# A change to a kernel

A Trainium2 kernel in raw Bass. Each change is traced through the code before it is run; then its result is given, and at the end why.

## The inputs

From the reference program:

~~~python
D_MODEL = 1024
BATCH = 1
SEQ = 1024
DEPTH = 1
A_HEADS = 4
A_HEAD_DIM = 64
A_WIDTH = A_HEADS * A_HEAD_DIM
A_DECAY_LORA = 64
A_ICL_LORA = 64
A_GATE_LORA = 128
A_LN_EPS = 64e-5
B_HEADS = 4
B_HEAD_DIM = 64
B_WIDTH = B_HEADS * B_HEAD_DIM
B_CONV = 4
B_CHUNK = 128
C_Q_HEADS = 8
C_KV_HEADS = 2
C_HEAD_DIM = 64
C_WIDTH = C_Q_HEADS * C_HEAD_DIM
C_KV_WIDTH = C_KV_HEADS * C_HEAD_DIM
WINDOW = 128
C_BLOCK = 128
N_BRANCH = 3
N_GROUPS = 4
EXPERTS_PER_GROUP = 8
N_EXPERTS = N_GROUPS * EXPERTS_PER_GROUP
TOP_K = 2
D_EXPERT = 512
MOE_BLOCK = 128
EPS = 1e-6
ADA_GATE_INIT = 0.5
A_SIZES = (A_WIDTH, A_WIDTH, A_WIDTH, A_DECAY_LORA, A_ICL_LORA, A_GATE_LORA)
A_SHIFT_WIDTH = sum(A_SIZES)
REST_SIZES = (B_WIDTH, B_WIDTH, B_WIDTH, B_WIDTH, B_HEADS, B_HEADS,
              C_WIDTH, C_KV_WIDTH, C_KV_WIDTH, N_BRANCH * D_MODEL)
N_IN = A_SHIFT_WIDTH + sum(REST_SIZES)
kernel_name = 'hybrid_rwkv7_mlstm_swa_hmoe_block'
~~~

The reference program's inputs, by name, type and shape:

~~~text
x: float32 [1, 1024, 1024]
c: float32 [1, 1024]
w_ada: float32 [1, 1024, 6144]
b_ada: float32 [1, 6144]
norm1_g: float32 [1, 1024]
norm2_g: float32 [1, 1024]
w_in: float32 [1, 1024, 5896]
mu_a: float32 [1, 1024]
w0_a: float32 [1, 256]
w2_a: float32 [1, 64, 256]
a0_a: float32 [1, 256]
a2_a: float32 [1, 64, 256]
g2_a: float32 [1, 128, 256]
kk_a: float32 [1, 256]
ka_a: float32 [1, 256]
rk_a: float32 [1, 4, 64]
lnx_g_a: float32 [1, 256]
lnx_b_a: float32 [1, 256]
conv_w_b: float32 [1, 4, 512]
conv_b_b: float32 [1, 512]
bi_b: float32 [1, 4]
bf_b: float32 [1, 4]
hn_g_b: float32 [1, 4, 64]
qn_g_c: float32 [1, 64]
kn_g_c: float32 [1, 64]
sink_c: float32 [1, 8]
w_br_a: float32 [1, 256, 1024]
w_br_b: float32 [1, 256, 1024]
w_br_c: float32 [1, 512, 1024]
w_out: float32 [1, 1024, 1024]
w_rg: float32 [1, 1024, 4]
b_rg: float32 [1, 4]
w_re: float32 [1, 1024, 32]
b_re: float32 [1, 32]
w_e_in: float32 [1, 32, 1024, 1024]
w_e_out: float32 [1, 32, 512, 1024]
~~~

## The kernel

This version passes the check below. Parts that the changes do not touch are left out, as marked.

~~~python
import concourse.bass as bass
from concourse import mybir
from contextlib import ExitStack
T, D = 1024, 1024
P = 128
NT, KT = T // P, D // P
H, N = 4, 64
CH = 8
NG, NE, TOPK, DE = 4, 32, 2, 512
CAP = 96
NX = (T * TOPK - 1) // CAP
NB = NE + NX
NBP = 56
QT = 32
EPS, A_EPS = 1e-6, 64e-5
KAPPA = 0.6065306597126334
BIG = 1e30
def hybrid_block(nc, I, out, dram):
# ... lines 19 to 25 stand in the diff
        PS = [ctx.enter_context(nc.psum_tensor(f"bank{i}", [P, 512], f32))[:, :] for i in range(8)]
        sems = {}
        def sem(name):
            if name not in sems:
                sems[name] = ctx.enter_context(nc.semaphore(name))
            return sems[name]
        def view(off, *dims):
            n = 1
            for d in dims:
                n *= d
            v = SB[:, off:off + n]
            if len(dims) == 2:
                v = v.rearrange("p (a b) -> p a b", a=dims[0])
            if len(dims) == 3:
                v = v.rearrange("p (a b c) -> p a b c", a=dims[0], b=dims[1])
            return v
        G_AX, G_LF, G_Z, G_D, G_MR, G_ARGS, B_CLEARED = range(1, 8)
        G_F, G_ZT, G_ZM, G_MT = range(1, 5)
        F_B, F_A = 2 * NT, 4 * NT
# ... lines 45 to 54 left out
        HT = view(8192, KT, T)
        PA = view(16384, 8, T)
        ADA = [view(16384, 8, 512), view(20480, 8, 512)]
        ADA_W = [ADA[0], ADA[1], view(24576, 8, 512), RING[1]]
        QK = view(24576, 4, T)
        VO = view(28672, NT, 512)
        XP = [view(28672 + 2048 * i, 2, D) for i in range(4)]
        XB = [XP[t // 2][:, t % 2] for t in range(NT)]
        QC = view(32768, 4, T)
        KC = view(36864, 9 * P)
        VC = view(38016, 9, 2, 65)
        TMP0 = 39296
        CS = view(TMP0, 2, 9, 129)
        KK = view(TMP0 + 2322, 2, T)
        BA = view(TMP0 + 4370, 2, T)
        TMP1 = TMP0 + 6418
        RAW = [view(TMP1, 1028), view(TMP1 + 1028, 1028)]
        at = [TMP1 + 2056]
        def small(*dims):
# ... lines 74 to 78 left out
            assert at[0] <= 52992, at[0]
# ... lines 80 to 91 left out
        wr = small(KT, 36)
# ... lines 93 to 102 left out
        vrow = view(TMP0 + 1024, P)
# ... lines 104 to 111 left out
        ada_r = [view(TMP0 + 5416, 512), view(TMP0 + 4096, 512)]
        acc = small(512)
        acc3 = RAW[1][:, 512:1024]
        c_sc = view(TMP0, 8, 2 * P)
        c_pT = view(TMP0 + 2048, 16, P)
        c_q = view(TMP0 + 4096, 4, P)
        c_y = view(TMP0 + 4608, 8, N)
        c_mx, c_nm, c_es, c_dn = (view(TMP0 + 5120 + 8 * i, 8) for i in range(4))
        c_k = view(TMP0 + 5160, 2 * P)
        c_sq = view(TMP0, T)
        c_rs = [view(TMP0 + 1024, 512), view(TMP0 + 1536, 512)]
        b0 = [TMP0 + 5416]
        def btmp(*dims):
# ... lines 125 to 129 left out
            assert b0[0] <= TMP1
# ... lines 131 to 136 left out
        b0[0] = TMP0
# ... lines 138 to 142 left out
        assert b0[0] <= TMP0 + 5416
# ... lines 144 to 146 left out
        m_sg = [view(2816, 512), view(3328, 512)]
        ga_o = view(4096, T)
        mp, m_t = view(4096, T), view(5120, 512)
        WA = view(5632, 2, D)
        a0_ = [28672]
        def atmp(*dims):
# ... lines 153 to 157 left out
            if 36864 < a0_[0] < TMP0 < a0_[0] + n:
# ... lines 159 to 161 left out
            assert a0_[0] <= TMP0 and (a0_[0] <= 28672 or n + a0_[0] > 28672)
# ... lines 163 to 169 left out
        halves = (slice(0, N), slice(N, P))
        a_ar, a_bk = atmp(2, 2, P), atmp(2, 2, P)
        a_v, a_rk = atmp(2, P), view(TMP1, 2, P)
        a_sg = view(TMP1 + 256, P)
        a_wr = view(TMP1 + 384, 2, P)
        a_e = view(TMP1 + 640, 2, 129)
        a_ei = view(TMP1 + 898, 2, P)
        a_qs = view(TMP1 + 1154, 2, N)
        a_st = view(TMP1 + 1282, 2, N)
        a_gs = view(TMP1 + 1410, 2, N)
        a_nb, a_g = view(TMP1 + 1538, 2), view(TMP1 + 1540, 2)
        a_pb = view(TMP1 + 1542, 2)
        a_y = view(TMP1 + 1544, H, N)
        a_t4, a_m4, a_bon = view(TMP1 + 1800, H), view(TMP1 + 1804, H), view(TMP1 + 1808, H)
        a_y2 = acc[:, 0:256].rearrange("p (h n) -> p h n", h=H)
# ... lines 185 to 208 stand in the diff
        r_m1, r_m2 = rtmp(NT, NE), rtmp(NT, NE)
        r_em, r_t = rtmp(NT, NE), rtmp(NT, NE)
        r_nx, r_cum, r_ov, r_io = (rtmp(NE) for _ in range(4))
# ... lines 212 to 224 left out
        WE = [[view(12288 * s + 4096 * j, 4, 1024) for j in range(3)] for s in range(2)]
        e_xs = [view(24576, D), view(25600, D)]
        e_xT = [view(26624, KT, CAP), view(27648, KT, CAP)]
# ... lines 228 to 234 stand in the diff
            return ap.unsqueeze(2).to_broadcast([ap.shape[0], ap.shape[1], n])
        def mm(o, l, r, start=True, stop=True):
            return nc.tensor.matmul(o, l, r, start=start, stop=stop)
        V, A, G, E = nc.vector, nc.scalar, nc.gpsimd, nc.tensor
        TT, TS, STT = V.tensor_tensor, V.tensor_scalar, V.scalar_tensor_tensor
        w_in = I["w_in"][0].rearrange("(k p) n -> p k n", p=P)
        w_ada = I["w_ada"][0].rearrange("(k p) n -> p k n", p=P)
        w_out = I["w_out"][0].rearrange("(k p) n -> p k n", p=P)
# ... lines 243 to 245 left out
        x_t = I["x"][0].rearrange("(t p) n -> t p n", p=P)
        out_t = out[0].rearrange("(t p) n -> t p n", p=P)
        x1_t = x1_d.rearrange("(t p) n -> t p n", p=P)
        xn_t = xn_d.rearrange("(t p) n -> t p n", p=P)
        ys_b = yslot_d.rearrange("(b p) n -> b p n", p=CAP)
# ... lines 251 to 281 left out
        m_in = [(sem("wide_in0"), 80), (sem("wide_in1"), 80), (s_slot[0], slot_target[2]), (s_slot[1], slot_target[3])]
# ... lines 283 to 294 left out
        def _(sp):
            for i in range(4):
                sp.dma_start(XP[i], x_t[2 * i:2 * i + 2].rearrange("t p n -> p t n")).then_inc(sem(f"rows_in{i}"), 16)
            sp.wait_ge(sem("vecs_in"), 16 * len(vec_rows))
            def ada(i):
# ... lines 300 to 303 left out
                dst = ADA_W[i] if i < 4 else ADA[i % 2]
                loaded = s_slot[1] if i == 3 else sem("wide_in2") if i == 2 else sem(f"wide_in{i % 2}")
                sp.dma_start(dst, w_ada[:, :, 512 * i:512 * i + 512]).then_inc(loaded, 16)
            def weights(r):
# ... lines 308 to 311 left out
                for dst, src in slot_loads(r):
                    sp.dma_start(dst, src).then_inc(s_slot[r % 2], 16)
# ... lines 314 to 316 left out
            for dst, src in smalls:
                sp.dma_start(dst, src).then_inc(sem("small_in"), 16)
# ... lines 319 to 327 left out
            def columns(dst, o, c):
                sp.dma_start(dst, w_in[:, :, ds(o + P * c, P)]).then_inc(sem("fill_w"), 16)
# ... lines 330 to 332 left out
            sp.dma_start(WA, w_bra).then_inc(sem("merge_w"), 16)
            with sp.Fori(1, NT) as c:
                sp.wait_ge(sem("fill"), 2 * c)
                columns(FW, 0, c)
            sp.wait_ge(sem("fill"), F_B)
            columns(FW, OFF_G, 0)
            def first_gate(c):
                sp.wait_ge(sem("ga_out"), 2 * c)
                sp.dma_start(ga_d[ds(c - 1, 1)].rearrange("o p n -> (o p) n"), ga_o).then_inc(sem("part_st"), 16)
            with sp.Fori(1, NT) as c:
                sp.wait_ge(sem("fill"), F_B + 2 * c)
                columns(FW, OFF_G, c)
                first_gate(c)
            def weights_c(c):
                columns(FW, OFF_G + 2 * D, c)
                for a in range(2):
                    sp.dma_start(FWC[64 * a:64 * a + 64], w_brc[a, :, :, ds(P * c, P)]).then_inc(sem("fill_w"), 16)
            def weights_b(c):
                sp.dma_start(FWB, w_in[:, :, ds(OFF_G + D + P * c, P)]).then_inc(sem("fill_wb"), 16)
                sp.dma_start(FBB, w_brb[:, :, ds(P * c, P)]).then_inc(sem("fill_wb"), 16)
            sp.wait_ge(sem("fill"), F_A)
# ... lines 354 to 399 stand in the diff
                sp.wait_ge(sem("win_used"), e - 1)
                w_in_half(e, s, 1)
# ... lines 402 to 414 stand in the diff
                for s in range(2):
                    next_weights(2 * i + s, s, True)
            sp.wait_ge(sem("y"), 2 * (NE - 2))
            w_out_of(NE - 1, 1)
# ... lines 419 to 424 left out
            with sp.If(n_extra > 0):
                with sp.Fori(0, NX) as j:
                    with sp.If(n_extra > j):
                        e = sp.value_load(i_ex[0:1, ds(j, 1)], min_val=0, max_val=NE - 1)
                        sp.wait_ge(sem("extra_go"), j + 1)
                        for k in range(2):
                            sp.dma_start(WE[1][k], I["w_e_in"][0, ds(e, 1), 512 * k:512 * k + 512, :]
                                         .rearrange("a (k p) n -> p (a k) n", p=P)).then_inc(sem("extra_w"), 16)
                        sp.dma_start(WE[1][2], I["w_e_out"][0, ds(e, 1)]
# ... lines 434 to 439 left out
        def _(pool):
# ... lines 441 to 447 left out
            G.affine_select(out=ident, in_=ident, compare_op=ALU.not_equal, fill=1.0, base=0,
                            pattern=[[-1, P]], channel_multiplier=1).then_inc(sem("setup_pool"), 1)
            link(G.memset(msk, 1.0))
            for k, op in ((0, ALU.is_gt), (1, ALU.is_ge)):
                link(G.affine_select(out=msk[:, k, :], in_=msk[:, k, :], compare_op=op, fill=0.0, base=0,
                                pattern=[[1, P]], channel_multiplier=-1))
                link(G.affine_select(out=msk[:, k + 2, :], in_=msk[:, k + 2, :], compare_op=op, fill=0.0, base=0,
# ... lines 455 to 459 left out
            for a in range(2):
                link(G.memset(blk1[64 * a:64 * a + 64, 64 * a:64 * a + 64], 1.0))
                link(G.memset(hd2[64 * a:64 * a + 64, a:a + 1], 1.0))
                link(G.affine_select(out=id64[64 * a:64 * a + 64, :], in_=id64[64 * a:64 * a + 64, :], compare_op=ALU.not_equal,
                                fill=1.0, base=0, pattern=[[-1, N]], channel_multiplier=1))
            for q in range(7):
# ... lines 466 to 469 left out
                link(G.affine_select(out=v, in_=v, compare_op=ALU.is_ge, fill=0.0, base=0,
                                     pattern=[[-2 * n, m], [0, n]], channel_multiplier=1))
                link(G.affine_select(out=v, in_=v, compare_op=ALU.is_gt, fill=0.0, base=n,
# ... lines 473 to 475 left out
            link(G.affine_select(out=dist, in_=dist, compare_op=ALU.is_ge, fill=BIG, base=P,
                                 pattern=[[0, 2], [-1, 2 * P]], channel_multiplier=1))
            link(G.affine_select(out=dist, in_=dist, compare_op=ALU.is_gt, fill=BIG, base=0,
# ... lines 479 to 492 left out
            def attn(c, first=False):
                if not first:
                    pool.wait_ge(sem("c_scores"), c)
                G.tensor_copy(c_k, KC[:, ds(P * c, 2 * P)])
# ... lines 497 to 503 left out
            def mlstm(c, first=False):
# ... lines 505 to 508 left out
                G.tensor_copy(b_v[:, :, 0:64], VO[:, ds(c, 1), 0:256].rearrange("p o (h n) -> p (o h) n", h=H))\
                    .then_inc(sem("mix_staged"), 1)
                pool.wait_ge(sem("b_exp"), c + 1)
                G.tensor_tensor(b_e, b_e, U.unsqueeze(1).to_broadcast([P, H, P]), ALU.mult).then_inc(sem("b_masked"), 1)
# ... lines 513 to 518 stand in the diff
                if not first:
                    pool.wait_ge(sem("a_tr"), c)
                G.tensor_copy(a_v, PA[:, 4:6, ts(c, P)]).then_inc(sem("mix_staged"), 1)
                pool.wait_ge(sem("a_sm"), 4 * c + 4)
                if not first:
                    pool.wait_ge(sem("a_A1"), 7 * c)
                    pool.wait_ge(sem("a_Tt"), 7 * c)
                for q in range(6):
# ... lines 527 to 542 stand in the diff
                .then_inc(sem("setup_pool"), 1)
            pool.wait_ge(sem("setup_pool"), R_IOTA)
            G.iota(r_iP, pattern=[[1, P]], base=0, channel_multiplier=0, allow_small_or_imprecise_dtypes=True)\
                .then_inc(sem("setup_pool"), 1)
            pool.wait_ge(sem("o_mm"), 16)
# ... lines 548 to 552 left out
            def gather(e, s, wait):
                G.tensor_copy(i_ix[s], i_tab[:, ds(e, 1)]).then_inc(sem("ix_set"), 1)
# ... lines 555 to 558 left out
                pool.indirect_dma_start(out=e_xs[s][0:CAP], out_offset=None, in_=xn_d,
                                        in_offset=bass.IndirectOffsetOnAxis(ap=i_ix[s][0:CAP], axis=0),
                                        bounds_check=T - 1, oob_is_err=False)\
# ... lines 562 to 570 left out
            with pool.If(n_extra > 0):
                with pool.Fori(0, NX) as j:
                    with pool.If(n_extra > j):
                        pool.wait_ge(sem("extra_go"), j + 1)
                        G.tensor_copy(i_ix[2], i_tab[:, ds(NE + j, 1)]).then_inc(sem("ix_set"), 1)
                        pool.wait_ge(sem("ix_set"), NE + 1 + j)
                        pool.sem_inc(sem("gather_go"), 1)
                        pool.indirect_dma_start(out=e_xs[1][0:CAP], out_offset=None, in_=xn_d,
                                                in_offset=bass.IndirectOffsetOnAxis(ap=i_ix[2][0:CAP], axis=0),
                                                bounds_check=T - 1, oob_is_err=False)\
# ... lines 581 to 587 left out
            for t in range(NT):
                if t >= 4:
                    pool.wait_ge(sem("f_sum"), t - 3)
                for k, ix in enumerate((i_s1, i_s2)):
                    pool.indirect_dma_start(out=f_y[t % 4][k], out_offset=None, in_=yslot_d,
# ... lines 593 to 595 left out
        def _(pe):
# ... lines 597 to 599 left out
            def ada_row(i):
                pe.wait_ge(sem(f"wide_in{i}"), 16)
                for k in range(KT):
                    ins = mm(PS[7 - i][0:1, :], cond[:, k:k + 1], ADA_W[i][:, k, :], k == 0, k == KT - 1)
# ... lines 604 to 620 left out
            def x_transposes(t):
                pe.wait_ge(sem("x_norm"), t + 1)
# ... lines 623 to 625 left out
                for k in range(KT):
# ... lines 627 to 648 left out
            def group(width, operands, ready=None):
# ... lines 650 to 652 left out
                for k in range(KT):
# ... lines 654 to 656 left out
                    ins = mm(b[:, 0:width], l, r, k == 0, k == KT - 1)
# ... lines 658 to 713 left out
            def attn_fill(c, first, j0, j1):
                for j in range(j0, j1):
# ... lines 716 to 721 left out
                    if k == 7:
                        ins.then_inc(sem("fill"), 1)
# ... lines 724 to 756 left out
            def fill(c, first, j0, j1):
                for j in range(j0, j1):
# ... lines 759 to 764 left out
                    if k == 7:
                        ins.then_inc(sem("fill"), 1)
# ... lines 767 to 806 left out
            for p in range(2):
                for half in range(2):
                    hs = slice(512 * half, 512 * half + 512)
# ... lines 810 to 812 left out
                    mm(PS[2 * (q % 2) + 1], w2a2[64:128, ts(p, P)], PA[64:128, 6, hs]).then_inc(sem("a_lora"), 1)
# ... lines 814 to 820 left out
            def side(c, first, j0, j1):
                for n, k, n_of in fill_sums[j0:j1]:
                    hs, third = slice(512 * (n % 2), 512 * (n % 2) + 512), n < 2
                    if k == 0:
# ... lines 825 to 828 left out
                        if n or not first:
                            pe.wait_ge(sem("m_sg"), 4 * c + n)
                    if k == 8 and (n or not first):
                        pe.wait_ge(sem("m_prod"), 4 * c + n)
                    if k < 8:
                        ins = mm(PS[6], (FW if third else FWB)[:, k, :], HT[:, k, hs], k == 0, k == 7)
                    else:
                        w, y = (FWC, YT[4:8]) if third else (FBB, YT[2:4])
                        ins = mm(PS[7], w[:, k - 8, :], y[k - 8][:, hs], k == 8, k == n_of - 1)
                    if k == 7 or k == n_of - 1:
                        ins.then_inc(sem("fill"), 1)
            def tmix(c, first=False):
# ... lines 841 to 893 left out
                pe.wait_ge(sem("a_sg"), c + 1)
                for p in range(2):
                    mm(PS[0][:, ds(256 + 2 * p, 2)], a_rk[:, p, :], hd2)
                mm(PS[1][:, 256:512], a_sg, g2s).then_inc(sem("a_gb"), 1)
# ... lines 898 to 904 left out
                for h in range(H):
                    a, p = h % 2, h // 2
                    rows = slice(64 * a, 64 * a + 64)
                    mm(PS[3][rows, ts(p, P)], a_WU[:, h, 0:N], a_sm[:, h, 1, :])
                    ins = mm(PS[4][rows, ts(p, N)], a_WU[:, h, 0:N], a_tok[:, 0, ts(h, N)])
                for h in range(H):
                    a, p = h % 2, h // 2
                    rows = slice(64 * a, 64 * a + 64)
                    mm(PS[5][rows, ds(256 + 64 * p, N)], a_tok[:, 1, ts(h, N)], a_tok[:, 2, ts(h, N)], True, False)
                    ins = mm(PS[5][rows, ds(256 + 64 * p, N)], a_tok[:, 0, ts(h, N)], a_WU[:, h, N:P], False, True)
# ... lines 915 to 923 left out
                for h in range(H):
                    a, p = h % 2, h // 2
                    rows = slice(64 * a, 64 * a + 64)
# ... lines 927 to 932 left out
                    ins = E.transpose(PS[0][:, ts(p, P)], a_y[:, 2 * p:2 * p + 2, :].rearrange("p a n -> p (a n)"), ident)
                ins.then_inc(sem("mix_yT"), 1)
                pe.wait_ge(sem("mix_done"), 2 * NT + c + 1)
# ... lines 936 to 954 stand in the diff
                pe.wait_ge(sem("xT_a"), HT_A + t + 1)
                pe.wait_ge(sem("xT_v"), HT_V + t + 1)
                if t:
                    pe.wait_ge(sem("r_lg"), t)
                for k in range(KT):
# ... lines 960 to 970 stand in the diff
            router(NT - 1)
            pe.wait_ge(sem("router_dve"), R_MS)
            members = r_t.rearrange("p t e -> p (t e)")
# ... lines 974 to 981 left out
            def xT(e, s):
                for k in range(KT):
# ... lines 984 to 995 left out
            def hT():
                for q in range(3):
                    E.transpose(PS[2][:, ts(q, CAP)], e_h[0:CAP, q, :], ident[0:CAP, 0:CAP])
                for t in range(3):
                    ins = E.transpose(PS[2][:, ds(3 * CAP + QT * t, QT)], e_h[CAP:P, t, :], ident[CAP:P, CAP:P])
# ... lines 1001 to 1081 left out
        def _(act):
# ... lines 1083 to 1087 left out
            for dst, src in vec_rows:
                act.dma_start(dst, src).then_inc(sem("vecs_in"), 16)
            def squares(t):
                act.wait_ge(sem(f"rows_in{t // 2}"), 16)
# ... lines 1092 to 1098 left out
            A.activation(ss[:, 0:4], ss[:, 0:4], ACT.Sqrt, scale=1.0 / D, bias=EPS).then_inc(sem("x_ss"), 1)
# ... lines 1100 to 1103 left out
            A.activation(ss[:, 4:8], ss[:, 4:8], ACT.Sqrt, scale=1.0 / D, bias=EPS).then_inc(sem("x_ss"), 1)
# ... lines 1105 to 1133 left out
            def c_tile(dst, i):
# ... lines 1135 to 1139 left out
                for half in range(2):
                    act.wait_ge(sem("proj_out"), g[0] - 1 + half)
                    A.activation(c_sq[:, ts(half, 512)], dst[:, ts(half, 512)], ACT.Square).then_inc(sem("c_sq"), 1)
            def row(n):
# ... lines 1144 to 1148 left out
                act.dma_start(gates_d[n // 2:n // 2 + 1, ts(n % 2, 512)], rowb[0:1, :]).then_inc(sem("row_out"), 16)
# ... lines 1150 to 1160 left out
            for i in range(4):
                if i >= 2:
                    act.wait_ge(sem("b_conv"), i - 1)
                for half in range(2):
                    b = bank()
                    done(A.activation(RAW[i % 2][:, ds(3 + 512 * half, 512)], b, ACT.Copy))
# ... lines 1167 to 1172 left out
            for t in range(NT):
                b = bank()
                A.activation(VO[:, t, 256:512], b[:, 256:512], ACT.Sigmoid)
# ... lines 1176 to 1203 left out
            def mlstm(c, first=False):
# ... lines 1205 to 1212 left out
                if not first:
                    act.wait_ge(sem("part_st"), 16 * c)
                act.wait_ge(sem("fill"), F_B + 2 * c + 1)
                A.activation(ga_o[:, 0:512], PS[5], ACT.Copy).then_inc(sem("ga_out"), 1)
                root(b_ms, c + 1)
                act.wait_ge(sem("fill"), F_B + 2 * c + 2)
# ... lines 1219 to 1226 left out
            A.activation(PA[0:64, 6], PA[0:64, 6], ACT.Tanh).then_inc(sem("setup_act"), 1)
            q = 0
            for p in range(2):
                for half in range(2):
                    hs = slice(512 * half, 512 * half + 512)
                    act.wait_ge(sem("a_lora"), q + 1)
                    A.activation(KK[:, p, hs], PS[2 * (q % 2)], ACT.Sigmoid, bias=w0c[:, p:p + 1]).then_inc(sem("a_sig"), 1)
                    A.activation(BA[:, p, hs], PS[2 * (q % 2) + 1], ACT.Sigmoid, bias=a0c[:, p:p + 1]).then_inc(sem("a_sig"), 1)
                    q += 1
            A.activation(PA[:, 7], PA[:, 7], ACT.Sigmoid).then_inc(sem("setup_act"), 1)
            for q in range(4):
                act.wait_ge(sem("a_kk"), q // 2 + 1)
                A.activation(k_sq[q], KK[:, q // 2, ts(q % 2, 512)], ACT.Square).then_inc(sem("a_sq"), 1)
# ... lines 1240 to 1246 left out
            def gate(c, n, first=False):
                act.wait_ge(sem("fill"), F_A + 8 * c + 2 * n + 1)
                if n >= 2 or not first:
                    act.wait_ge(sem("m_prod"), 4 * c + n - 1)
                A.activation(m_sg[n % 2], PS[6], ACT.Sigmoid).then_inc(sem("m_sg"), 1)
            def tmix(c, first=False):
                act.wait_ge(sem("a_nb"), c + 1)
                for p in range(2):
                    A.activation(a_e[:, p, :], CS[:, p, ds(c, 1), :].rearrange("p o n -> p (o n)"), ACT.Exp,
                                 scale=-KAPPA, bias=a_nb[:, p:p + 1])
                    A.activation(a_ei[:, p, :], CS[:, p, ds(c, 1), 1:129].rearrange("p o n -> p (o n)"), ACT.Exp,
                                 scale=KAPPA, bias=a_pb[:, p:p + 1])
                A.activation(a_g, a_sgt, ACT.Exp, scale=-KAPPA).then_inc(sem("a_e"), 1)
                A.activation(a_sg, PA[:, 7, ts(c, P)], ACT.Copy).then_inc(sem("a_sg"), 1)
# ... lines 1261 to 1265 left out
                for q in range(1, 7):
                    act.wait_ge(sem("a_A1"), 7 * c + q + 1)
                    b = slice(0, P) if q < 6 else halves[1]
# ... lines 1269 to 1278 left out
                act.wait_ge(sem("mix_yT"), 2 * NT + c + 1)
                A.activation(PA[:, 0:2, ts(c, P)], PS[0][:, 0:256].rearrange("p (a n) -> p a n", a=2), ACT.Copy)\
                    .then_inc(sem("mix_done"), 1)
# ... lines 1282 to 1290 stand in the diff
                if t:
                    act.wait_ge(sem("o_ss"), t)
                link(A.activation(o_sq, o_x[t % 2], ACT.Square, accum_out=ss[:, t:t + 1]))
                A.activation(ss[:, t:t + 1], ss[:, t:t + 1], ACT.Sqrt, scale=1.0 / D, bias=EPS).then_inc(sem("o_ss"), 1)
                act.wait_ge(sem("x_norm"), NT + t + 1)
# ... lines 1296 to 1304 left out
            def xT_out(e, s):
                act.wait_ge(sem("xs_used"), e + 1)
                for k in range(KT):
# ... lines 1308 to 1320 left out
            def store_rows(b, y, stored):
                rows = ys_b[ds(b, 1)].rearrange("o p n -> (o p) n")
                act.dma_start(rows[0:CAP, 0:768], y[0:CAP, :]).then_inc(stored, 16)
                act.dma_start(rows[0:CAP, 768:D].rearrange("(t p) n -> p t n", p=QT),
                              y[CAP:P, :].rearrange("p (t n) -> p t n", t=3)).then_inc(stored, 16)
            def store(e, s):
                act.wait_ge(sem("y_out"), 2 * e + 2)
                store_rows(e, e_y[s], sem(f"y_st{s}"))
# ... lines 1329 to 1355 left out
            with act.If(n_extra > 0):
                with act.Fori(0, NX) as j:
                    with act.If(n_extra > j):
# ... lines 1359 to 1362 left out
                        store_rows(NE + j, e_y[0], sem("y_stx"))
# ... lines 1364 to 1375 left out
        def _(dve):
# ... lines 1377 to 1398 left out
            def norms(n):
                dve.wait_ge(sem("x_ss"), n + 1)
                link(V.reciprocal(rstd[:, 4 * n:4 * n + 4], ss[:, 4 * n:4 * n + 4]))
                for t in range(4 * n, 4 * n + 4):
                    TS(XB[t], XB[t], rstd[:, t:t + 1], None, ALU.mult).then_inc(sem("x_norm"), 1)
            def x_out(t):
                dve.wait_ge(sem("x_used"), t + 1)
                V.tensor_copy(HT[:, 4:8, ts(t, P)], PS[2 * (t % 2) + 1].rearrange("p (k n) -> p k n", k=4))\
# ... lines 1407 to 1444 left out
            def c_norm(i):
                dst = QC[:, i] if i < 4 else KC[:, P:]
# ... lines 1447 to 1506 left out
            def attn(c, row):
# ... lines 1508 to 1519 left out
                dve.wait_ge(sem("fill"), 2 * c + 1)
# ... lines 1521 to 1533 left out
                dve.wait_ge(sem("fill"), 2 * c + 2)
                V.tensor_copy(RAW[0][:, 515:1027], PS[1]).then_inc(sem("pa_out"), 1)
                dve.wait_ge(sem("pa_out"), 2 * c + 2)
                pa = PA[:, ds(c, 1), :].rearrange("p o n -> p (o n)")
                lk(TT(pa, RAW[0][:, 2:2 + T], RAW[0][:, 3:3 + T], ALU.subtract))
                STT(pa, pa, mu[:, ds(c, 1)], RAW[0][:, 3:3 + T], ALU.mult, ALU.add).then_inc(sem("a_shift"), 1)
# ... lines 1540 to 1549 left out
            def mlstm(c):
# ... lines 1551 to 1556 left out
                for h in range(H):
                    ins = TS(b_e[:, h, :], PS[0][:, ts(h, P)], g_Z[:, ds(4 * c + h, 1)], 0.0, ALU.subtract, ALU.max)
# ... lines 1559 to 1570 left out
                for h in range(H):
                    a, p = h % 2, h // 2
                    rows = slice(64 * a, 64 * a + 64)
                    ins = STT(b_st[rows, p, :], b_st[rows, p, :], g_dec[rows, ds(4 * c + h, 1)], PS[7][rows, ds(65 * p, 65)],
# ... lines 1575 to 1588 left out
                TT(b_hh, b_hh, VO[:, ds(c, 1), 256:512].rearrange("p o (h n) -> p (o h) n", h=H), ALU.mult).then_inc(sem("mix_y"), 1)
# ... lines 1590 to 1596 left out
            for p in range(2):
                for c in range(NT):
                    ins = V.tensor_tensor_scan(out=CS[:, p, c, 1:129], data0=ones, data1=KK[:, p, ts(c, P)], initial=0.0,
                                               op0=ALU.mult, op1=ALU.add)
                link(ins)
                TS(KK[:, p], PA[:, 2 + p], kkc[:, p:p + 1], None, ALU.mult).then_inc(sem("a_kk"), 1)
# ... lines 1603 to 1605 left out
            for q in range(4):
                p, hs = q // 2, slice(512 * (q % 2), 512 * (q % 2) + 512)
                link(TS(tmp, BA[:, p, hs], kac[:, p:p + 1], kac1[:, p:p + 1], ALU.mult, ALU.add))
                link(TT(PA[:, 2 + p, hs], PA[:, 2 + p, hs], tmp, ALU.mult))
                dve.wait_ge(sem("a_ss"), q + 1)
                TS(k_rn[p][:, hs], PS[4 + q], 1e-24, None, ALU.max).then_inc(sem("root_asked"), 1)
            for p in range(2):
                dve.wait_ge(sem("root_done"), ROOT_KK + 2 * p + 2)
                link(TT(KK[:, p], KK[:, p], k_rn[p], ALU.mult))
                TT(BA[:, p], BA[:, p], KK[:, p], ALU.mult).then_inc(sem("a_kkn"), 1)
# ... lines 1616 to 1618 left out
            dve.wait_ge(sem("a_prep"), 1)
            chain0 = chain[0]
            def gated(c, n, first=False):
# ... lines 1622 to 1628 stand in the diff
                TT(dst, m_sg[n % 2], PS[7], ALU.mult).then_inc(sem("m_prod"), 1)
            def tmix(c, first=False):
                lk = body_link(15, c, begin=chain0)
                mid = CS[:, :, ds(c, 1), 64].rearrange("p a o -> p (a o)")
                TS(a_pb, mid, -KAPPA, None, ALU.mult)
                TS(a_nb, mid, KAPPA, None, ALU.mult)
                lk(TT(a_sgt, CS[:, :, ds(c, 1), 128].rearrange("p a o -> p (a o)"), mid, ALU.subtract))
                TT(a_sgt, a_sgt, CS[:, :, ds(c + 1, 1), 64].rearrange("p a o -> p (a o)"), ALU.add).then_inc(sem("a_nb"), 1)
                cs = ts(c, P)
                for p in range(2):
                    ins = STT(a_rk[:, p, :], PA[:, p, cs], rkc[:, p:p + 1], PA[:, 2 + p, cs], ALU.mult, ALU.mult)
                ins.then_inc(sem("a_rk"), 1)
                dve.wait_ge(sem("a_e"), c + 1)
                STT(a_ar[:, :, 0, :], KK[:, :, cs], -1.0, a_e[:, :, 0:128], ALU.mult, ALU.mult)
                TT(a_ar[:, :, 1, :], PA[:, 0:2, cs], a_e[:, :, 1:129], ALU.mult)
                TT(a_bk[:, :, 0, :], BA[:, :, cs], a_ei, ALU.mult)
                TT(a_bk[:, :, 1, :], PA[:, 2:4, cs], a_ei, ALU.mult).then_inc(sem("a_abkr"), 1)
# ... lines 1646 to 1676 left out
                for p in range(2):
                    ins = TS(a_gs[:, p, :], PS[5][:, ds(256 + 64 * p, N)], a_g[:, p:p + 1], None, ALU.mult)
# ... lines 1679 to 1681 left out
                for h in range(H):
                    a, p = h % 2, h // 2
                    rows = slice(64 * a, 64 * a + 64)
# ... lines 1685 to 1708 left out
                assert lk.n[0] == 15, lk.n
            tmix(0, True)
            with dve.Fori(1, NT) as c:
                tmix(c)
            chain[0] += 15 * NT
# ... lines 1714 to 1722 stand in the diff
            TT(gt2, gt2, gt2b, ALU.add)
            def router(t):
                dve.wait_ge(sem("x_used"), NT + t + 1)
# ... lines 1726 to 1729 left out
                TT(r_lg[:, t, :], PS[6][:, 0:36], br, ALU.add).then_inc(sem("r_lg"), 1)
            for t in range(NT):
                if t >= 2:
                    dve.wait_ge(sem(f"xn_st{t % 2}"), 16 * (t // 2))
                for j in range(2):
                    dve.wait_ge(sem("o_mm"), 2 * t + j + 1)
                    TT(o_n[t % 2][:, ts(j, 512)], PS[2 * (t % 2) + j], gt1[:, ts(j, 512)], ALU.mult).then_inc(sem("o_out"), 1)
                dve.wait_ge(sem("o_out"), 2 * t + 2)
                dve.wait_ge(sem(f"rows_in{t % 2}"), 16 + 16 * (t // 2) + 16)
                TT(o_x[t % 2], o_x[t % 2], o_n[t % 2], ALU.add).then_inc(sem("o_x1"), 1)
                dve.wait_ge(sem("o_ss"), t + 1)
                r = rstd[:, t:t + 1]
                link(V.reciprocal(r, ss[:, t:t + 1]))
                TS(o_n[t % 2], o_x[t % 2], r, None, ALU.mult).then_inc(sem("x_norm"), 1)
# ... lines 1744 to 1747 left out
            dve.wait_ge(sem("r_lg"), NT)
# ... lines 1749 to 1751 left out
            gl = r_lg[:, :, 0:4]
# ... lines 1753 to 1761 left out
            for g in range(NG):
                ins = STT(em4[:, :, g, :], bc(r_g4[2][:, :, g], 8), -BIG, r_lg[:, :, 4 + 8 * g:12 + 8 * g], ALU.mult, ALU.add)
# ... lines 1764 to 1783 left out
            for t in range(NT):
                link(TT(r_pre[:, t + 1], r_pre[:, t], PS[6][:, ds(64 + NE * t, NE)], ALU.add))
# ... lines 1786 to 1788 left out
            for m in range(2, (T - 1) // CAP + 1):
# ... lines 1790 to 1796 left out
            link(TS(r_tok, r_tok, float(-T), None, ALU.add))
# ... lines 1798 to 1804 left out
            for m in range(2, (T - 1) // CAP + 1):
# ... lines 1806 to 1824 left out
            TS(i_tab, PS[7][:, 256:256 + NBP], float(T), None, ALU.add).then_inc(sem("router_dve"), 1)
# ... lines 1826 to 1830 left out
            def y_out(e, s, wait):
                for u in range(2):
# ... lines 1833 to 1835 left out
                    cols = slice(512 * u, 512 * u + (512, 256)[u])
                    TT(e_y[s][:, cols], PS[5 + u][:, 0:(512, 256)[u]], gt2[:, cols], ALU.mult).then_inc(sem("y_out"), 1)
# ... lines 1838 to 1867 left out
def kernel(**inputs):
# ... lines 1869 to 1872 left out
    arrays, I = {}, {}
    for name, a in inputs.items():
        a = np.ascontiguousarray(a)
        arrays[f"in_{name}"] = a
        I[name] = nc.dram_tensor(f"in_{name}", a.shape, mybir.dt.from_np(a.dtype), kind="ExternalInput").ap()
    f32, i32 = mybir.dt.float32, mybir.dt.int32
    out = nc.dram_tensor("out_0", (1, T, D), f32, kind="ExternalOutput").ap()
# ... lines 1880 to 1886 stand in the diff
~~~

## The check

Each version is built for the chip and then run in the instruction-level simulator with its race detector on. The run must end, and the outputs must be finite and agree with the reference within bounds. A version can fail by a data race, a semaphore race, a deadlock, NaN or inf, wrong values, a read of memory that it has not written, or a refusal by the build. The simulator fills memory that was never written with NaN and refuses most reads of bytes that still belong to an earlier tile.

## Change 1, to the kernel above

~~~diff
--- before.py
+++ after.py
@@ -19,7 +19,7 @@
     f32, i32 = mybir.dt.float32, mybir.dt.int32
     ALU, ACT, AX = mybir.AluOpType, mybir.ActivationFunctionType, mybir.AxisListType.X
     ds, ts = bass.ds, bass.ts
-    x1_d, xn_d, yslot_d, gates_d, ga_d, mp_d = dram
+    x1_d, xn_d, yslot_d, gates_d, ga_d = dram
     ctx = ExitStack()
     with ctx:
         SB = ctx.enter_context(nc.sbuf_tensor("arena", [P, 52992], f32))[:, :]
@@ -185,24 +185,24 @@
         a_sgt = view(TMP1 + 1812, 2)
         k_sq = [view(30720, 512), view(31232, 512), RAW[0][:, 0:512], RAW[1][:, 0:512]]
         k_rn = [view(31744, T), view(36864, T)]
-        MT = [HT[:, c] for c in range(8)]
-        GA = [view(TMP0 + T * c, T) for c in range(6)] + [view(26624, T), view(27648, T)]
+        GA = [HT[:, c] for c in range(KT)]
+        MP = [PA[:, 2 + t] for t in range(6)] + [KK[:, 0], KK[:, 1]]
         YT = [PA[:, 0], PA[:, 1], QK[:, 0], QK[:, 1], QC[:, 0], QC[:, 1], QC[:, 2], QC[:, 3]]
-        WO = [view(22528, 8, 512), view(18432, 8, 512)]
+        WO = [view(32768, 8, 512), view(24576, 8, 512)]
         o_x = [view(28672 + 1024 * i, D) for i in range(2)]
         o_n = [view(30720 + 1024 * i, D) for i in range(2)]
         gt1, gtb = view(36864, D), view(37888, D)
         o_hT = view(TMP0 + 1024, KT, P)
-        o_sq = view(TMP0 + 2048, D)
-        r_lg = view(TMP0 + 3072, NT, 36)
-        r0_ = [TMP0 + 3072 + 288]
+        o_sq = view(TMP0, D)
+        r_lg = view(TMP0 + 4370, NT, 36)
+        r0_ = [TMP0 + 4370 + 288]
         def rtmp(*dims):
             n = 1
             for d in dims:
                 n *= d
             v = view(r0_[0], *dims)
             r0_[0] += n
-            assert r0_[0] <= TMP1 + 2056
+            assert r0_[0] <= TMP1 + 1056
             return v
         r_8 = [rtmp(NT) for _ in range(10)]
         r_g4 = [rtmp(NT, NG) for _ in range(3)]
@@ -228,7 +228,7 @@
         e_h, e_hT, e_g = view(32768, 3, P), view(33280, 4, CAP), view(33792, 3, P)
         e_y = [view(34304, 768), view(35328, 768)]
         E_GU = [PS[3], PS[4], PS[7]]
-        gt2, gt2b = view(38912, 768), e_y[1]
+        gt2, gt2b = view(38912, 384 * 2), view(TMP1 + 1056, 768)
         f_x = [view(1024 * t, D) for t in range(NT)]
         f_y = [[view(12288 + 2048 * i, D), view(12288 + 2048 * i + 1024, D)] for i in range(4)]
         def bc(ap, n):
@@ -354,46 +354,47 @@
             weights_c(0)
             weights_b(0)
             first_gate(NT)
-            def part(c):
-                sp.wait_ge(sem("m_added"), 2 * c)
-                sp.dma_start(mp_d[ds(c - 1, 1)].rearrange("o p n -> (o p) n"), mp).then_inc(sem("part_st"), 16)
             with sp.Fori(1, NT) as c:
                 sp.wait_ge(sem("fill"), F_A + 8 * c - 4)
                 weights_c(c)
                 sp.wait_ge(sem("fill"), F_A + 8 * c)
                 weights_b(c)
-                part(c)
-            part(NT)
+            sp.wait_ge(sem("fill"), F_A + 8 * NT - 4)
+            sp.dma_start(WO[0], w_out[:, :, 0:512]).then_inc(sem("merge_w"), 16)
+            sp.wait_ge(sem("fill"), F_A + 8 * NT - 1)
+            sp.wait_ge(sem("part_st"), 16 * NT)
+            for i in range(4):
+                sp.dma_start(HT[:, 2 * i:2 * i + 2], ga_d[2 * i:2 * i + 2].rearrange("c p n -> p c n")).then_inc(m_in[i][0], 16)
             sp.wait_ge(sem("mix_done"), 3 * NT)
-            sp.wait_ge(sem("fill"), F_A + 8 * NT)
-            sp.wait_ge(sem("part_st"), 32 * NT)
-            for c in range(KT):
-                if c >= 4:
-                    sp.wait_ge(sem("m_sg"), 4 * NT + c - 3)
-                sp.dma_start(GA[c], ga_d[c]).then_inc(m_in[c % 4][0], 16)
-                sp.dma_start(MT[c], mp_d[c]).then_inc(m_in[c % 4][0], 16)
-            for j in range(2):
-                sp.dma_start(WO[j], w_out[:, :, 512 * j:512 * j + 512]).then_inc(sem("merge_w"), 16)
+            sp.dma_start(WO[1], w_out[:, :, 512:1024]).then_inc(sem("merge_w"), 16)
             sp.wait_ge(sem("row_out"), 16 * 4)
             sp.dma_start(gt1, gates_d[0:1, :].to_broadcast([P, D])).then_inc(sem("gate_in"), 16)
             sp.dma_start(gtb, I["b_ada"][:, 2 * D:3 * D].to_broadcast([P, D])).then_inc(sem("gate_in"), 16)
-            sp.wait_ge(sem("m_added"), 2 * NT + 2)
             for dst, src in ((gt2, gates_d[1:2, :]), (gt2b, I["b_ada"][:, 5 * D:6 * D])):
                 sp.dma_start(dst[0:CAP, :], src[:, 0:768].to_broadcast([CAP, 768])).then_inc(sem("gt2_in"), 16)
                 for t in range(3):
                     sp.dma_start(dst[CAP:P, ts(t, 256)], src[:, 768:D].to_broadcast([QT, 256])).then_inc(sem("gt2_in"), 16)
-            for t in range(NT):
-                if t >= 2:
-                    sp.wait_ge(sem(f"rows_st{t % 2}"), 16 * (t // 2))
-                    sp.wait_ge(sem("x_norm"), NT + t - 1)
-                    sp.wait_ge(sem("o_ss"), t - 1)
-                sp.dma_start(o_x[t % 2], x_t[t]).then_inc(sem(f"rows_in{t % 2}"), 16)
             def w_in_half(e, s, j):
                 sp.dma_start(WE[s][j], I["w_e_in"][0, ds(e, 1), 512 * j:512 * j + 512, :]
                              .rearrange("a (k p) n -> p (a k) n", p=P)).then_inc(sem(f"win{s}{j}_in"), 16)
             def w_out_of(e, s):
                 sp.dma_start(WE[s][2], I["w_e_out"][0, ds(e, 1)]
                              .rearrange("a (k p) n -> p (a k) n", p=P)).then_inc(sem(f"wout{s}_in"), 16)
+            for t in range(NT):
+                if t == 2:
+                    sp.wait_ge(sem("m_pair"), 16)
+                    sp.wait_ge(sem("m_added"), 2 * NT + 16)
+                    for j in range(2):
+                        w_in_half(0, 0, j)
+                    w_out_of(0, 0)
+                    w_in_half(1, 1, 0)
+                if t >= 2:
+                    sp.wait_ge(sem(f"rows_st{t % 2}"), 16 * (t // 2))
+                    sp.wait_ge(sem("x_norm"), NT + t - 1)
+                    sp.wait_ge(sem("o_ss"), t - 1)
+                sp.dma_start(o_x[t % 2], x_t[t]).then_inc(sem(f"rows_in{t % 2}"), 16)
+            sp.wait_ge(sem("o_mm"), 4)
+            w_in_half(1, 1, 1)
             def next_weights(e, s, older):
                 sp.wait_ge(sem("win_half"), e - 1)
                 w_in_half(e, s, 0)
@@ -402,13 +403,6 @@
                 if older:
                     sp.wait_ge(sem("y"), 2 * (e - 2))
                 w_out_of(e - 1, 1 - s)
-            sp.wait_ge(sem("m_pair"), 16)
-            for j in range(2):
-                w_in_half(0, 0, j)
-            sp.wait_ge(sem("o_mm"), 16)
-            for j in range(2):
-                w_in_half(1, 1, j)
-            w_out_of(0, 0)
             next_weights(2, 0, False)
             next_weights(3, 1, True)
             with sp.Fori(2, NE // 2) as i:
@@ -513,6 +507,10 @@
             mlstm(0, True)
             with pool.Fori(1, NT) as c:
                 mlstm(c)
+            def by_tile(v):
+                return v.rearrange("p (t n) -> p t n", n=P)
+            def add_to(dst, v):
+                return G.tensor_tensor(dst, dst, by_tile(v), ALU.add)
             pool.wait_ge(sem("slots_zero"), 16 * NX)
             pool.wait_ge(sem("a_prep"), 1)
             def tmix(c, first=False):
@@ -527,16 +525,25 @@
                     for b in halves:
                         G.tensor_tensor(a_lo[q][b], a_sm[b, :, 0, b], lvl[b, q, b].unsqueeze(1).to_broadcast([N, H, N]),
                                         ALU.mult).then_inc(sem("a_lo"), 1)
-                for half in range(2):
-                    pool.wait_ge(sem("m_prod"), 4 * c + 3 + half)
-                    G.tensor_tensor(mp[:, ts(half, 512)], mp[:, ts(half, 512)], m_t, ALU.add).then_inc(sem("m_added"), 1)
+                pool.wait_ge(sem("a_sg"), c + 1)
+                pool.wait_ge(sem("m_prod"), 4 * c + 3)
+                G.tensor_tensor(PA[:, 2:6, ts(c, P)], by_tile(mp[:, 0:512]), by_tile(m_t), ALU.add).then_inc(sem("m_added"), 1)
+                pool.wait_ge(sem("m_prod"), 4 * c + 4)
+                G.tensor_tensor(PA[:, 6:8, ts(c, P)], by_tile(mp[:, 512:768]), by_tile(m_t[:, 0:256]), ALU.add)
+                G.tensor_tensor(KK[:, :, ts(c, P)], by_tile(mp[:, 768:1024]), by_tile(m_t[:, 256:512]), ALU.add)\
+                    .then_inc(sem("m_added"), 1)
             tmix(0, True)
             with pool.Fori(1, NT) as c:
                 tmix(c)
             for n in range(16):
-                c, hs = n // 2, slice(512 * (n % 2), 512 * (n % 2) + 512)
+                c = n % KT
                 pool.wait_ge(sem("m_prod"), 4 * NT + n + 1)
-                G.tensor_tensor(MT[c][:, hs], MT[c][:, hs], GA[c][:, hs], ALU.add).then_inc(sem("m_added"), 1)
+                if n < KT:
+                    ins = add_to(PA[:, 2:6, ts(c, P)], GA[c][:, 0:512])
+                else:
+                    add_to(PA[:, 6:8, ts(c, P)], GA[c][:, 512:768])
+                    ins = add_to(KK[:, :, ts(c, P)], GA[c][:, 768:1024])
+                ins.then_inc(sem("m_added"), 1)
             pool.wait_ge(sem("o_mm"), 2)
             link(G.iota(r_i4, pattern=[[1, NG]], base=0, channel_multiplier=0, allow_small_or_imprecise_dtypes=True))
             G.iota(r_io, pattern=[[1, NE]], base=0, channel_multiplier=0, allow_small_or_imprecise_dtypes=True)\
@@ -936,19 +943,18 @@
             for c in range(NT):
                 tmix(c, c == 0)
             pe.wait_ge(sem("merge_w"), 16)
+            pe.wait_ge(sem("m_prod"), 4 * NT)
             for n in range(16):
-                if n < 4:
-                    pe.wait_ge(sem("m_prod"), 4 * NT)
-                else:
+                if n >= 4:
                     pe.wait_ge(sem("m_prod"), 4 * NT + n - 3)
                 for k in range(2):
-                    ins = mm(PS[n % 4], WA[:, k, ts(n // 2, P)], YT[k][:, ts(n % 2, 512)], k == 0, k == 1)
+                    ins = mm(PS[4 + n % 4], WA[:, k, ts(n % KT, P)], YT[k][:, ts(n // KT, 512)], k == 0, k == 1)
                 ins.then_inc(sem("m_pair"), 1)
-            pe.wait_ge(sem("m_added"), 2 * NT + 16)
-            pe.wait_ge(sem("m_prod"), 4 * NT + 16)
             pe.wait_ge(sem("merge_w"), 48)
             def router(t):
                 pe.wait_ge(sem("x_norm"), NT + t + 1)
+                if t == 0:
+                    pe.wait_ge(sem("m_prod"), 4 * NT + 16)
                 for k in range(KT):
                     ins = E.transpose(PS[4 + k // 4][:, ts(k % 4, P)], o_n[t % 2][:, ts(k, P)], ident)
                 ins.then_inc(sem("x_used"), 1)
@@ -960,11 +966,13 @@
                     ins = mm(PS[6][:, 0:36], o_hT[:, k, :], wr[:, k, :], k == 0, k == KT - 1)
                 ins.then_inc(sem("r_mm"), 1)
             for t in range(NT):
+                if t in (0, 4):
+                    pe.wait_ge(sem("m_added"), 2 * NT + (16 if t else 8))
                 for j in range(2):
                     if t >= 2:
                         pe.wait_ge(sem("o_out"), 2 * (t - 2) + j + 1)
                     for k in range(KT):
-                        ins = mm(PS[2 * (t % 2) + j], MT[k][:, ts(t, P)], WO[j][:, k, :], k == 0, k == KT - 1)
+                        ins = mm(PS[2 * (t % 2) + j], MP[t][:, ts(k, P)], WO[j][:, k, :], k == 0, k == KT - 1)
                     ins.then_inc(sem("o_mm"), 1)
                 if t:
                     router(t - 1)
@@ -1282,9 +1290,10 @@
             tmix(0, True)
             with act.Fori(1, NT) as c:
                 tmix(c)
-            for c in range(KT):
-                act.wait_ge(m_in[c % 4][0], m_in[c % 4][1] + 32 * (c // 4) + 32)
-                A.activation(GA[c], GA[c], ACT.Sigmoid).then_inc(sem("m_sg"), 1)
+            for n in range(16):
+                c, hs = n % KT, ts(n // KT, 512)
+                act.wait_ge(m_in[c // 2][0], m_in[c // 2][1] + 16)
+                A.activation(GA[c][:, hs], GA[c][:, hs], ACT.Sigmoid).then_inc(sem("m_sg"), 1)
             for t in range(NT):
                 act.wait_ge(sem("o_x1"), t + 1)
                 act.dma_start(x1_t[t], o_x[t % 2]).then_inc(sem(f"rows_st{t % 2}"), 16)
@@ -1622,7 +1631,7 @@
                 dve.wait_ge(sem("fill"), F_A + 8 * c + 2 * n + 2)
                 dve.wait_ge(sem("m_sg"), 4 * c + n + 1)
                 if n == 0:
-                    dve.wait_ge(sem("part_st"), 16 * NT + 16 * c)
+                    dve.wait_ge(sem("part_st") if first else sem("m_added"), 16 * NT if first else 2 * c)
                 if n == 3 or (n == 2 and not first):
                     dve.wait_ge(sem("m_added"), 2 * c + n - 2)
                 dst = mp[:, ts(n, 512)] if n < 2 else m_t
@@ -1714,9 +1723,9 @@
             dve.wait_ge(sem("mix_done"), 2 * NT + NT)
             for n in range(16):
                 dve.wait_ge(sem("m_pair"), n + 1)
-                dve.wait_ge(sem("m_sg"), 4 * NT + n // 2 + 1)
-                ga = GA[n // 2][:, ts(n % 2, 512)]
-                TT(ga, ga, PS[n % 4], ALU.mult).then_inc(sem("m_prod"), 1)
+                dve.wait_ge(sem("m_sg"), 4 * NT + n + 1)
+                ga = GA[n % KT][:, ts(n // KT, 512)]
+                TT(ga, ga, PS[4 + n % 4], ALU.mult).then_inc(sem("m_prod"), 1)
             dve.wait_ge(sem("gate_in"), 32)
             link(TT(gt1, gt1, gtb, ALU.add))
             dve.wait_ge(sem("gt2_in"), 128)
@@ -1880,7 +1889,7 @@
     dram = [nc.dram_tensor(n, s, d, kind="Internal").ap() for n, s, d in (
         ("x1", (T, D), f32), ("xnorm", (T, D), f32), ("y_slots", (NB * CAP, D), f32),
         ("gate_rows", (2, D), f32),
-        ("first_gate", (KT, P, T), f32), ("merged_part", (KT, P, T), f32))]
+        ("first_gate", (KT, P, T), f32))]
     hybrid_block(nc, I, out, dram)
     r = run_bass_kernel_spmd(nc, [arrays], core_ids=[0])
     return r.results[0]["out_0"]
~~~

### Trace

1. The hunks in diff order.
- `dram` loses `mp_d`.
- Views: `GA` moves onto `HT`. New `MP` sits on `PA[:, 2:8]` and `KK`. `WO`, `o_sq`, `r_lg` and the `rtmp` limit move. `gt2b` moves; `gt2` is written `384 * 2`.
- SP: `part` goes; `WO[0]`, gate, `WO[1]`, gt2, `o_x` and expert loads are reordered, with changed waits.
- Pool: the tmix add writes `PA[:, 2:8]` and `KK`; the final loop adds `GA` into them.
- PE: pair sums move to banks 4 to 7, the waits move, and the stationary operand is `MP[t]`.
- ACT: 16 half sigmoids. DVE: the `gated` wait and the `GA` indexing. Host: one DRAM tensor fewer.

2. Address table, in floats per partition: `HT` 8192–16384, `PA` 16384–24576, `QK` 24576–28672, `QC` 32768–36864, `KC` 36864–38016, `VC` 38016–39186, `TMP0` = 39296, `CS` 39296–41618, `KK` 41618–43666, `BA` 43666–45714, `TMP1` = 45714, `RAW` up to 47770.

3. Is `QC` free when `WO[0]` (32768–36864) is loaded? `side` reads `YT[4:8]`, which is `QC`, for n<2 and gives two `fill` increments per n, 8 per c. The wait `F_A + 8 * NT - 4` is the end of n=1 at c=7. Those are the last `QC` reads, so the load is clear.

4. `WO[1]` covers `QK`, read as `YT[2:4]`. `F_A + 8 * NT - 1` alone leaves the last FBB sum open, but `mix_done >= 3 * NT` follows. That increment comes after the `mix_yT` transposes, at the end of PE's `tmix`. The Trainium skill (TensorE: Matmul & The Clock Gate) states that matmuls complete in program order, so the last sum is done.

5. Gates into `HT`: the 63rd `fill` increment past `F_A` is k==7 of n=3 at c=7, the last read of `HT`. `part_st >= 128` is the eight first-gate stores, and no other store increments it now. Each `m_in[i]` takes one DMA of 16, and ACT waits base+16 with `c // 2`. The shapes agree: [P,2,T] on both sides.

6. Does the add in `tmix` overwrite live columns? It writes columns ts(c,P) of `PA[:, 2:8]` and `KK`. The chunk's readers are DVE's `a_rk`, `a_ar` and `a_bk`, Pool's own `a_v`, and ACT's `a_sg`. `a_sm >= 4c+4` lies behind `a_abkr`, and `a_sg >= c+1` is waited on explicitly. Later chunks read other columns. `PA[:, 0:2]` is untouched.

7. Layout: tiles 0–3 take mp[0:512], 4–5 take 512:768, `KK` takes 768:1024. `MP[t][:, ts(k,P)]` is then feature chunk k by tokens of tile t, which is what `WO[j][:, k, :]` needs. In the last loop n=0..7 covers the first halves and n=8..15 the second, matching ACT and DVE indices. PE waits `m_added` 24 before t=0 and 32 before t=4, in agreement.

8. Reuse of `mp` and `m_t`: first n=0 waits `part_st` 128, because `ga_o` shares 4096–5120. Later trips wait `m_added` 2c; n=2 waits 2c and n=3 waits 2c+1. At c=7 these are 14, 14 and 15. Each refill follows the add that read it.

9. Does Pool's n=15 read unsettled bytes? It reads `PA[:, 6:8]` and `KK` columns of c=7, written under `m_added` 16, and no printed wait on 16 comes back to Pool first. The same partitions, hence the same Q7 cores, are involved. The Trainium skill (GPSIMD Engine Reference) warns about partitions that a different core wrote, and says a core starts N+1 after finishing its share of N. About fifteen Pool instructions lie between. A small risk remains if the detector demands a semaphore here.

10. Banks: pair sums in 4–7 start after `m_prod` 32 and `mix_done` 24. From n=4 the wait `4 * NT + n - 3` frees the bank just multiplied. `router(0)` waits `m_prod` 48 before transposing into banks 4 and 5. `o_mm` uses 0–3, disjoint from the pair sums.

11. Expert weights: `WE[0]` covers 0–12288 (`WA`, `HT[0:4]`) and `WE[1][0]` 12288–16384. Both follow `m_pair` 16 and `m_added` 32. `WE[1][1]` covers `PA[0:4]`, that is `YT[0:2]`, `MP[0]` and `MP[1]`; `o_mm` 4 means tiles 0 and 1 are read. `WE[1][2]` comes later, behind `win_half` 1, which PE reaches after all the tiles. No cycle appears: the waits for t==2 need only the merge.

12. `rtmp`: the start is TMP0+4658 and the limit TMP0+7474, giving 2816 floats. The printed tiles take 80+96+512+512+128 = 1328; lines 212 to 224 are left out, so no total can be formed. `gt2b` at TMP1+1056 to TMP1+1824 starts exactly at the limit and lies on `a_*` scratch; `mix_done` 24 precedes its load, with the DVE tail left out.

13. `gt2` and the moved `o_sq`: `view(38912, 384 * 2)` is 768 floats, 38912–39680. `o_sq = view(TMP0, D)` is 39296–40320. Do they overlap while both live? The shared range is 39296–39680: `gt2` columns 384–767 and `o_sq` columns 0–383. Before the change `o_sq` began at 41344, clear of it.

14. Lifetimes: SP fills `gt2`; DVE waits `gt2_in` 128 and executes `TT(gt2, gt2, gt2b, ALU.add)` before its tile loop. For each t DVE increments `o_x1`, then ACT runs `A.activation(o_sq, o_x[t % 2], ACT.Square, ...)`, writing all 1024 columns on every partition. At t=0 that already replaces `gt2` columns 384–767 by squares of x1; at t=7 the last squares remain. No printed line reloads `gt2`.

15. Readers: `y_out` does `TT(e_y[s][:, cols], PS[5 + u]..., gt2[:, cols], ALU.mult)` with columns 0:512 and 512:768, so both halves read the damaged part. Partitions 0–95 lose model columns 384–767; partitions 96–127 lose parts of columns 896–1023 in two of the three blocks.

16. Is that ordered or a race? The DVE add precedes `o_x1` in DVE order. ACT's last square precedes the `o_ss` that DVE awaits before `y_out`. All the accesses are ordered, so the detector has nothing to report, and the squares are finite. The result is expert outputs scaled by squared activations in place of the gate.

17. Weighing: the overlap of step 13 happens on every schedule and corrupts about half of the expert gate, with finite values. The Pool read of step 9 is only possible as a report, and the space sum of step 12 is open. The forecast is wrong values.

Verdict before the run: it gives wrong values (chance of passing: 5 in 100).

### Result

The version failed with a data race.

~~~text
RaceCondition: Single-core race (core 0)
READ(arena) without proper synchronization with prior op WRITE(arena) which is Pool instruction #243, but this READ is only synchronized with Pool instructions through #242.
Prior Instruction I-659 :  PL TensorTensor out=[dt.float32@arena_set:R[Pool_tmp_664][[52992, 128], [1024, 2], [1, 128]]] in=[dt.float32@arena_set+4608:[[52992, 128], [1, 256]], dt.float32@arena_set+5120:[[52992, 128], [1, 256]]] op=AluOpType.add 
Current Instruction I-713 :  PL TensorTensor wait:S[m_prod]>=48 out=[dt.float32@arena_set+23424:[[52992, 128], [1024, 2], [1, 128]]] in=[dt.float32@arena_set+23424:[[52992, 128], [1024, 2], [1, 128]], dt.float32@arena_set+15872:[[52992, 128], [1, 256]]] op=AluOpType.add 
~~~

## Trying a fix

Step 9: I-659 (Pool #243) writes `PA[:, 6:8]` without an increment; I-713 (n=15, `m_prod` 48) reads it, covered through #242, likely by DVE's `m_added` 15. Pool must wait for 16 before the final loop. Step 13's overlap also needs mending: `o_sq` can take dead `gtb`.

~~~diff
--- before.py
+++ after.py
@@ -194,5 +194,5 @@
         gt1, gtb = view(36864, D), view(37888, D)
         o_hT = view(TMP0 + 1024, KT, P)
-        o_sq = view(TMP0, D)
+        o_sq = gtb
         r_lg = view(TMP0 + 4370, NT, 36)
         r0_ = [TMP0 + 4370 + 288]
@@ -536,4 +536,5 @@
             with pool.Fori(1, NT) as c:
                 tmix(c)
+            pool.wait_ge(sem("m_added"), 2 * NT)
             for n in range(16):
                 c = n % KT
~~~

The count 16 comes from the `KK` add behind #243, so both writes of chunk 7 are covered, and the count is reached before the loop, so no deadlock. `gtb` has exactly D columns; its only printed read precedes `o_x1`, which ACT awaits before the squares. A left-out use of 37888–38912, or a later reordered load that the first stop hid, remains the risk. A pass is likelier than not. Chance of passing: 82 in 100.

The patched version passed the check.

The run confirms the two hunks together; neither was tested alone, and the patched version was not run on a chip. The wait supplies the missing edge, and `o_sq` no longer lies on the live `gt2`, so both faults are cured. The wait stands before n=0 although n=15 is the read left open: a wait placed just before n=15 should also do, though that was not run. The wait gives the check the edge that it demands, and the pair looks harmless on a chip without it; the move of `o_sq` is what keeps the expert gate from being overwritten.

## Why change 1 failed

The checker's rule behind the message: a Pool read needs a wait or an explicit drain that covers the earlier Pool write, and queue order alone does not count. Before the change the final loop added `MT` and `GA`, which had come by DMA, so it read nothing that a Pool add in `tmix` had written.

For the second fault, which the race hid: bytes stay taken until their last reader, even against a write whose output nobody reads. Well-ordered accesses do not protect `gt2` from a write that falls between its making and its use.

On a chip the first pair looks harmless. Both operands start at partition 0, so each Q7 core reads only what it wrote, and the Trainium skill (TensorE: Matmul & The Clock Gate) calls GPSIMD strict FIFO per Q7. Chip behaviour not run.

The trace in hindsight. Step 9 had the exact read, the columns and the missing wait, then left it as "A small risk remains if the detector demands a semaphore here". It relied on the Q7 core map and on distance. Step 17 then forecast wrong values, where the run reported the race. The printed `pool.wait_ge(sem("setup_pool"), R_IOTA)`, on a semaphore that Pool itself raises, and the `link(...)` chains, whose body is left out, suggested that this kernel orders Pool against Pool by semaphore. "About fifteen" is also wrong: 1+8+14 = 23 Pool compute instructions lie between.

Steps 13 to 16 found a second fault, whose wrong values were not run because the race stopped first; the patched version lacks it. Step 15 miscounts partitions 96 to 127: block 1 loses columns 896–1023, block 2 all of 768–1023.

To carry over. When a change makes a Pool instruction read bytes that an earlier Pool instruction wrote, follow the writer's semaphore value back to a wait that reaches Pool before the read, and do the last trip by number: here the waits that lead back to Pool stopped at 15 of 16.
